# A change to a kernel

A Trainium2 kernel in Tile. Each change is traced through the code before it is run; then its result is given, and at the end why.

## The reference

~~~python
import numpy as np
def setup_inputs():
    B, N = 8, 2176
    return {
        "a": np.random.randn(B, N, N).astype(np.float32),
        "b": np.random.randn(B, N, N).astype(np.float32),
    }
def reference(a, b):
    prod = np.matmul(a, b)
    traces = np.diagonal(prod, axis1=1, axis2=2).sum(axis=-1)
    return traces.astype(np.float32)
import numpy as _np_drawn
_drawn = setup_inputs
def setup_inputs():
    _np_drawn.random.seed(228853995)
    return _drawn()
~~~

## The kernel

This version passes the check below.

~~~python
from contextlib import ExitStack
import concourse.bass as bass
import concourse.tile as tile
from concourse import mybir
from concourse.ordered_engine_set import OrderedEngineSet
from concourse._compat import with_exitstack
class Counted:
    def __init__(self, nc, name):
        self.sem, self.count = nc.alloc_semaphore(name), 0
    def by(self, ins, n=1):
        ins.then_inc(self.sem, n)
        self.count += n
        return self.count
@with_exitstack
def kernel_body(
    ctx: ExitStack,
    tc: tile.TileContext,
    a: bass.AP,
    b: bass.AP,
    out: bass.AP,
):
    nc = tc.nc
    P = 128
    BATCH, N, N2 = a.shape
    assert N == N2 and N % P == 0
    NT = N // P
    SIX, FIVE = 6, 5
    TWICE = 2 * SIX
    assert TWICE + FIVE == NT
    LAST = BATCH - 1
    FIRST = 2
    bf16 = mybir.dt.bfloat16
    f32 = mybir.dt.float32
    MUL, ADD = mybir.AluOpType.mult, mybir.AluOpType.add
    SLOTS = 3
    ON_TENSOR, CLOSE = 4, 6
    SHARE = N - ON_TENSOR * P
    def sbuf(name, shape, dtype):
        return nc.alloc_sbuf_tensor(name, shape, dtype).ap()
    def psum(name, shape):
        return nc.alloc_psum_tensor(name, shape, f32).ap()
    at = sbuf("at", [P, NT, N], bf16)
    a_six = sbuf("a_six", [P, TWICE, N], bf16)
    rows_b = sbuf("rows_b", [P, NT, N], bf16)
    five, b_six = rows_b[:, 0:FIVE, :], rows_b[:, FIVE:, :]
    identity32 = sbuf("identity32", [P, P], f32)
    identity16 = sbuf("identity16", [P, P], bf16)
    ones = sbuf("ones", [P, 1], f32)
    sums = sbuf("sums", [P, 2, BATCH], f32)
    columns = sbuf("columns", [P, BATCH + 2], f32)
    late = sbuf("late", [P, 8], f32)
    diagonal = sbuf("diagonal", [P, P], bf16)
    result = sbuf("result", [P, BATCH], f32)
    slots = [psum(f"aT{k}", [P, 8, P]) for k in range(SLOTS)]
    trace_ps = psum("trace", [P, 4 * P])[:, 0:P]
    total = psum("total", [P, 4 * P])[0:1, 0:BATCH]
    groups = [(0, SIX, FIVE), (SIX * P, SIX, FIVE + SIX), (TWICE * P, FIVE, 0)]
    def tiles_of(rows, start, m):
        words = rows.bitcast(f32)
        dst = at[:, :, start:start + P * m].rearrange("q v (p r) -> q v p r", r=m)
        pairs, singles = [], []
        for first, bm, v in groups:
            if bm % 2 == 0:
                for t in range(bm // 2):
                    pairs.append((v + 2 * t, first // 2 + t, bm // 2))
            else:
                singles += [(v + r, first + r, bm) for r in range(bm)]
        for v, c0, step in pairs:
            yield (
                [(f32, r, words[:, r, c0:c0 + step * (P - 1) + 1:step]) for r in range(m)],
                dst[:, v:v + 2, :, :],
                lambda ps: ps[:, 0:m, :].bitcast(bf16).rearrange("q r (p s) -> q s p r", s=2),
            )
        each = 16 // m
        for at0 in range(0, len(singles), each):
            some = singles[at0:at0 + each]
            yield (
                [
                    (bf16, n * m + r, rows[:, r, c0:c0 + step * (P - 1) + 1:step])
                    for n, (_, c0, step) in enumerate(some) for r in range(m)
                ],
                dst[:, some[0][0]:some[0][0] + len(some), :, :],
                lambda ps, k=len(some): ps.bitcast(bf16).rearrange("q a b -> q (a b)")[
                    :, 0:k * m * P
                ].rearrange("q (n r p) -> q n p r", r=m, p=P),
            )
    six_tiles = [
        t for g in range(2)
        for t in tiles_of(a_six[:, g * SIX:(g + 1) * SIX, :], g * SIX * P, SIX)
    ]
    five_tiles = list(tiles_of(five, TWICE * P, FIVE))
    tiles = five_tiles + six_tiles
    EACH, HEAD = len(tiles), len(five_tiles)
    NECK = HEAD + len(six_tiles) // 2
    on_vector = [n for n in range(EACH) if n % 4 == 3]
    on_scalar = [n for n in range(EACH) if n not in on_vector]
    assert HEAD - 1 in on_vector and on_scalar[-1] == EACH - 1
    UPTO_HEAD = 1 + on_vector.index(HEAD - 1)
    def flat(t):
        return t.rearrange("p r k -> p (r k)")
    def six(src):
        return src[0:TWICE * P, :].rearrange("(g p r) k -> p g (r k)", g=2, r=SIX)
    def rows_of(src, start, m, r0, r1):
        return src[start:start + P * m, :].rearrange("(p r) k -> p (r k)", r=m)[:, r0 * N:r1 * N]
    by_twos = "p (g r) k -> p g (r k)"
    class Piece:
        def __init__(self, v0, v1, lo=0, hi=N):
            self.v0, self.v1, self.lo, self.hi = v0, v1, lo, hi
            start, m, base = next(g for g in groups if g[2] <= v0 < g[2] + g[1])
            r0, r1 = v0 - base, v1 - base
            assert r1 <= m and (v1 - v0 == 1 or (lo, hi) == (0, N))
            self.dst = flat(rows_b[:, v0:v1, :])[:, lo:hi + (v1 - v0 - 1) * N]
            src = b[LAST, start:start + P * m, :].rearrange("(p r) k -> p (r k)", r=m)
            self.src = src[:, r0 * N + lo:(r1 - 1) * N + hi]
    END = NT - 1
    pieces = [
        Piece(0, 5), Piece(5, 9), Piece(9, 11), Piece(11, 13), Piece(13, 14), Piece(14, 15),
        Piece(15, 16), Piece(END, NT, 6 * P, N), Piece(END, NT, 2 * P, 6 * P), Piece(END, NT, 0, 2 * P),
    ]
    whole = [piece for piece in pieces if piece.v1 < NT]
    long, middle, short = pieces[len(whole):]
    def counted(name):
        return Counted(nc, name)
    def semaphore(name):
        return nc.alloc_semaphore(name)
    d_a6, d_a5, d_b6, d_b5 = (counted(f"load_{x}") for x in ("a6", "a5", "b6", "b5"))
    d_a12, d_row = counted("load_a12"), counted("load_row")
    d_late = [counted(f"late{n}") for n in range(len(pieces))]
    zeros, ready, rounded = counted("zeros"), counted("ready"), counted("rounded")
    moved, clear = semaphore("moved"), semaphore("clear")
    for_scalar, for_vector = semaphore("for_scalar"), semaphore("for_vector")
    free = [semaphore(f"free{k}") for k in range(SLOTS)]
    uses = [len(range(k, EACH, SLOTS)) for k in range(SLOTS)]
    landed = semaphore("landed")
    scalar_done, vector_done = counted("scalar_done"), counted("vector_done")
    product, added = counted("product"), counted("added")
    parts, summed, resulted = counted("parts"), counted("summed"), counted("resulted")
    joined = counted("joined")
    stored = counted("stored")
    gp, act, sp, dve, pe = nc.gpsimd, nc.scalar, nc.sync, nc.vector, nc.tensor
    words = flat(b_six[:, 0:2 * FIRST, :].bitcast(f32))
    def fetch(count, dst, src):
        count.by(gp.dma_start(out=dst, in_=src), 16)
    for r, issuer in enumerate((act, sp)):
        load = issuer.dma_start(
            out=words[:, r * N:(r + 1) * N], in_=rows_of(a[0], TWICE * P, FIVE, r, r + 1),
        )
        tc.no_tile_sem_insts.add(load.ins.name)
        d_row.by(load, 16)
    tc.close()
    tc.compile()
    fetch(d_a5, flat(five[:, FIRST:, :]), rows_of(a[0], TWICE * P, FIVE, FIRST, FIVE))
    fetch(d_a6, a_six.rearrange(by_twos, g=2), six(a[0]))
    for k in range(SLOTS):
        sp.sem_inc(free[k], 1 + uses[k])
    sp.sem_inc(clear)
    for n in range(BATCH):
        sp.wait_ge(d_a5.sem, 16 * (n + 1))
        if n == 0:
            sp.wait_ge(rounded.sem, 1)
        sp.sem_inc(moved)
        sp.wait_ge(d_a6.sem, 16 * (n + 1))
        sp.sem_inc(moved)
        if n == LAST:
            sp.wait_ge(d_a12.sem, 16)
        sp.sem_inc(moved)
    for k, piece in enumerate(whole):
        sp.wait_ge(d_late[k].sem, 16)
        sp.sem_inc(landed, piece.v1 - piece.v0)
    for n in range(BATCH):
        if n == 0:
            gp.wait_ge(zeros.sem, 2)
            for t in (identity32, identity16):
                ready.by(gp.affine_select(
                    out=t, in_=t, compare_op=mybir.AluOpType.not_equal, fill=1.0, base=0,
                    pattern=[[-1, P]], channel_multiplier=1,
                ))
        else:
            gp.wait_ge(product.sem, 2 * n - 1)
            fetch(d_a5, flat(five), rows_of(a[n], TWICE * P, FIVE, 0, FIVE))
            gp.wait_ge(scalar_done.sem, n)
            if n < LAST:
                fetch(d_a6, a_six.rearrange(by_twos, g=2), six(a[n]))
            else:
                for g, load in enumerate((d_a6, d_a12)):
                    fetch(
                        load, flat(a_six[:, g * SIX:(g + 1) * SIX, :]),
                        rows_of(a[n], g * SIX * P, SIX, 0, SIX),
                    )
        gp.wait_ge(for_vector, len(on_vector) * n + UPTO_HEAD)
        if n < LAST:
            fetch(d_b5, flat(five), rows_of(b[n], TWICE * P, FIVE, 0, FIVE))
            if n:
                gp.wait_ge(product.sem, 2 * n)
            fetch(d_b6, b_six.rearrange(by_twos, g=2), six(b[n]))
            continue
        for k, piece in enumerate(pieces):
            if k == 1:
                gp.wait_ge(product.sem, 2 * n)
            fetch(d_late[k], piece.dst, piece.src)
    upto = len(whole)
    gp.wait_ge(parts.sem, upto + 1)
    joined.by(gp.tensor_tensor(
        out=sums[:, 0, LAST:], in0=late[:, upto - 1:upto], in1=late[:, upto:upto + 1], op=ADD,
    ))
    gp.wait_ge(joined.sem, 1)
    gp.wait_ge(parts.sem, upto + 2)
    joined.by(gp.tensor_tensor(
        out=columns[:, 0:BATCH], in0=sums[:, 0, :], in1=sums[:, 1, :], op=ADD,
    ))
    act.wait_ge(d_row.sem, 16 * FIRST)
    rounded.by(act.copy(out=flat(five[:, 0:FIRST, :]), in_=words))
    with nc.Fori(0, BATCH, engines=OrderedEngineSet([act.engine])):
        act.wait_ge(clear, 1).then_inc(clear, -1)
        for k, t in enumerate(on_scalar):
            _, dst, view = tiles[t]
            act.wait_ge(for_scalar, 1 + k)
            ins = act.copy(out=dst, in_=view(slots[t % SLOTS]))
            ins.then_inc(free[t % SLOTS] if t != on_scalar[-1] else scalar_done.sem, 1)
        act.wait_ge(for_scalar, len(on_scalar)).then_inc(for_scalar, -len(on_scalar))
    ready.by(dve.memset(ones, 1.0))
    for t in (identity32, identity16):
        zeros.by(dve.memset(t, 0.0))
    zeros.by(dve.memset(diagonal, 0.0))
    dve.memset(sums, 0.0)
    def multiply_reduce(x, y, acc, out=None):
        return dve.tensor_tensor_reduce(
            out=x if out is None else out, in0=x, in1=y, scale=1.0, scalar=0.0,
            op0=MUL, op1=ADD, accum_out=acc,
        )
    once = nc.alloc_register(dve.engine, "once")
    dve.reg_mov(once, 1)
    with nc.Fori(
        0, dve.snap(once, min_val=1, max_val=BATCH), engines=OrderedEngineSet([dve.engine]),
        hint_back_edge=True,
    ):
        for n in range(BATCH):
            for k, t in enumerate(on_vector):
                _, dst, view = tiles[t]
                if k == 0 and n:
                    dve.wait_ge(product.sem, 2 * n).then_inc(clear, 1)
                dve.wait_ge(for_vector, len(on_vector) * n + k + 1)
                ins = dve.tensor_copy(out=dst, in_=view(slots[t % SLOTS]))
                if t != on_vector[-1]:
                    ins.then_inc(free[t % SLOTS], 1)
                else:
                    vector_done.by(ins)
            dve.wait_ge(vector_done.sem, n + 1).then_inc(free[on_vector[-1] % SLOTS], 1)
            dve.wait_ge(scalar_done.sem, n + 1).then_inc(free[on_scalar[-1] % SLOTS], 1)
            if n == LAST:
                continue
            for k, (load, t, v0) in enumerate(((d_b5, five, 0), (d_b6, b_six, FIVE))):
                dve.wait_ge(load.sem, 16 * (n + 1))
                product.by(multiply_reduce(
                    flat(at[:, v0:v0 + t.shape[1], :]), flat(t), sums[:, k, n:n + 1],
                ))
        for k, piece in enumerate(pieces):
            if piece is middle:
                continue
            if piece is whole[-1]:
                dve.wait_ge(parts.sem, k)
                parts.by(dve.reduce_sum(
                    out=late[:, k + 1:k + 2], in_=late[:, 0:k], axis=mybir.AxisListType.X,
                ))
            if piece in whole:
                acc = late[:, k:k + 1]
            else:
                acc = sums[:, 1, LAST:] if piece is long else columns[:, BATCH:BATCH + 1]
            end = piece.hi if piece is short else N - CLOSE * P if piece is long else SHARE
            dve.wait_ge(d_late[k].sem, 16)
            x, y = (t[:, piece.v0:piece.v1, piece.lo:end] for t in (at, rows_b))
            parts.by(multiply_reduce(x, y, acc))
        dve.wait_ge(added.sem, 1)
        parts.by(multiply_reduce(identity32, trace_ps, columns[:, BATCH + 1:], out=diagonal))
        dve.wait_ge(summed.sem, 1)
        resulted.by(dve.tensor_copy(out=result[:1, :], in_=total))
    alone = OrderedEngineSet([pe.engine])
    with nc.Fori(0, 2, engines=alone) as turn:
        fork = nc.cur_bb
        pe.br_eq(turn, 1, on_true="close", on_false="stream")
        with nc.body("close", valid_engines=alone):
            last = on_scalar[-1] % SLOTS
            pe.wait_ge(free[last], 1 + uses[last])
            pe.matmul(trace_ps, diagonal, diagonal, start=True, stop=False)
            x, y = flat(at), flat(rows_b)
            with nc.Fori(SHARE, SHARE + END * N, N, engines=alone) as first:
                pe.wait_ge(landed, 1).then_inc(landed, -1)
                for c in range(ON_TENSOR):
                    block = bass.ds(first + c * P, P)
                    pe.matmul(trace_ps, x[:, block], y[:, block], start=False, stop=False)
            for k, piece in enumerate(pieces):
                if piece in (long, middle):
                    pe.wait_ge(d_late[k].sem, 16)
                    for c in range(N - CLOSE * P if piece is long else piece.lo, piece.hi, P):
                        block = slice(END * N + c, END * N + c + P)
                        ins = pe.matmul(
                            trace_ps, x[:, block], y[:, block],
                            start=False, stop=piece is middle and c + P == piece.hi,
                        )
            added.by(ins)
            pe.br("meet")
        with nc.body("stream", valid_engines=alone):
            pe.wait_ge(ready.sem, 3)
            with nc.Fori(0, BATCH, engines=alone, hint_back_edge=True):
                for n, (moves, _, _) in enumerate(tiles):
                    use, k = divmod(n, SLOTS)
                    ps = slots[k]
                    if n == 0:
                        pe.wait_ge(moved, 1)
                    if use:
                        pe.wait_ge(free[k], 1 + use)
                    else:
                        pe.wait_ge(free[k], 1 + uses[k]).then_inc(free[k], -uses[k])
                    if n == HEAD:
                        pe.wait_ge(moved, 2)
                    elif n == NECK:
                        pe.wait_ge(moved, 3).then_inc(moved, -3)
                    for dtype, place, src in moves:
                        if dtype == f32:
                            last = pe.transpose(ps[:, place, :], src, identity32)
                        else:
                            ps16 = ps.bitcast(bf16).rearrange("q a b -> q (a b)")
                            last = pe.transpose(ps16[:, place * P:(place + 1) * P], src, identity16)
                    last.then_inc(for_vector if n in on_vector else for_scalar, 1)
            pe.br("meet")
        nc.switch_bb("meet", parent=fork)
    pe.wait_ge(joined.sem, 2)
    pe.matmul(total, ones, columns[:, 0:BATCH], start=True, stop=False)
    for k in range(2):
        pe.wait_ge(parts.sem, len(whole) + 3 + k)
        ins = pe.matmul(
            total[:, LAST:], ones, columns[:, BATCH + k:BATCH + k + 1], start=False, stop=k == 1,
        )
    summed.by(ins)
    sp.wait_ge(resulted.sem, 1)
    stored.by(sp.dma_start(
        out=out.rearrange("(a b) -> a b", a=1), in_=result[:1, :],
    ), 16)
    sp.wait_ge(stored.sem, 16)
_INS = ['a', 'b']
_OUTS = [((8,), 'float32')]
def kernel(**inputs):
    import numpy as _np
    import concourse.bacc as _bacc
    import concourse.tile as _tile
    from concourse import mybir as _mybir
    from concourse.bass_utils import run_bass_kernel_spmd as _run
    nc = _bacc.Bacc("TRN2", target_bir_lowering=False, num_devices=1)
    arrays, args = {}, []
    for name in _INS:
        a = _np.ascontiguousarray(inputs[name])
        if a.dtype.kind in "iu":
            a = a.astype(_np.int64)
        arrays[f"in_{name}_dram"] = a
        args.append(nc.dram_tensor(f"in_{name}_dram", a.shape, _mybir.dt.from_np(a.dtype), kind="ExternalInput").ap())
    for i, (shape, dtype) in enumerate(_OUTS):
        dt = _mybir.dt.from_np(_np.dtype(dtype))
        args.append(nc.dram_tensor(f"out_{i}_dram", shape, dt, kind="ExternalOutput").ap())
    with _tile.TileContext(nc) as tc:
        kernel_body(tc, *args)
    r = _run(nc, [arrays], core_ids=[0])
    got = tuple(r.results[0][f"out_{i}_dram"] for i in range(len(_OUTS)))
    return got[0]
~~~

## The check

Each version is built for the chip and then run in the instruction-level simulator with its race detector on. The run must end, and the outputs must be finite and agree with the reference within bounds. A version can fail by a data race, a semaphore race, a deadlock, NaN or inf, wrong values, a read of memory that it has not written, or a refusal by the build. The simulator fills memory that was never written with NaN and refuses most reads of bytes that still belong to an earlier tile. Tile gives a tile its slot at its first write; tiles of one tag take their slots in the order in which the code first writes them, while other ready work may be reordered; a deadlock over slots is found when the kernel is built.

## Change 1, to the kernel above

~~~diff
--- before.py
+++ after.py
@@ -275,6 +275,7 @@
         dve.wait_ge(summed.sem, 1)
         resulted.by(dve.tensor_copy(out=result[:1, :], in_=total))
     alone = OrderedEngineSet([pe.engine])
+    MOSTLY = 12
     with nc.Fori(0, 2, engines=alone) as turn:
         fork = nc.cur_bb
         pe.br_eq(turn, 1, on_true="close", on_false="stream")
@@ -288,16 +289,7 @@
                 for c in range(ON_TENSOR):
                     block = bass.ds(first + c * P, P)
                     pe.matmul(trace_ps, x[:, block], y[:, block], start=False, stop=False)
-            for k, piece in enumerate(pieces):
-                if piece in (long, middle):
-                    pe.wait_ge(d_late[k].sem, 16)
-                    for c in range(N - CLOSE * P if piece is long else piece.lo, piece.hi, P):
-                        block = slice(END * N + c, END * N + c + P)
-                        ins = pe.matmul(
-                            trace_ps, x[:, block], y[:, block],
-                            start=False, stop=piece is middle and c + P == piece.hi,
-                        )
-            added.by(ins)
+            pe.wait_ge(d_late[len(whole)].sem, MOSTLY)
             pe.br("meet")
         with nc.body("stream", valid_engines=alone):
             pe.wait_ge(ready.sem, 3)
@@ -324,6 +316,16 @@
                     last.then_inc(for_vector if n in on_vector else for_scalar, 1)
             pe.br("meet")
         nc.switch_bb("meet", parent=fork)
+    for k, piece in enumerate(pieces):
+        if piece in (long, middle):
+            pe.wait_ge(d_late[k].sem, 16)
+            for c in range(N - CLOSE * P if piece is long else piece.lo, piece.hi, P):
+                block = slice(END * N + c, END * N + c + P)
+                ins = pe.matmul(
+                    trace_ps, x[:, block], y[:, block],
+                    start=False, stop=piece is middle and c + P == piece.hi,
+                )
+    added.by(ins)
     pe.wait_ge(joined.sem, 2)
     pe.matmul(total, ones, columns[:, 0:BATCH], start=True, stop=False)
     for k in range(2):
~~~

### Trace

1. The diff, hunk by hunk.
- Hunk 1 adds the Python constant `MOSTLY = 12`.
- Hunk 2 removes from the "close" body the loop over `long` and `middle` (waits on `d_late[7]` and `d_late[8]` at 16, matmuls into `trace_ps`, `added.by(ins)`). In its place stands `pe.wait_ge(d_late[len(whole)].sem, MOSTLY)`.
- Hunk 3 puts the same loop and `added.by(ins)` after `nc.switch_bb("meet", parent=fork)`, ahead of `pe.wait_ge(joined.sem, 2)`. It touches `at`, `rows_b`, `trace_ps`, `d_late[7]`, `d_late[8]`, `added`.

2. Constants. N = 2176, NT = 17, END = 16, SHARE = 2176 − 512 = 1664, `N - CLOSE * P` = 1408. `pieces` has 10 entries. `whole` keeps those with `v1 < 17`, which is 7 pieces, indices 0 to 6. So `long` = index 7 (columns 768..2176), `middle` = index 8 (256..768), `short` = index 9 (0..256). The new wait is on `d_late[7]`, the semaphore of `long`.

3. Where does "meet" lie? The line `nc.switch_bb("meet", parent=fork)` is indented inside `with nc.Fori(0, 2, engines=alone) as turn:`. The moved `for k, piece in enumerate(pieces):` is indented four spaces, the level of the `with`, so it follows the loop. Does it run twice and add the last row twice, or raise `added` to 2? Turn 0 takes "stream", turn 1 takes "close", the loop exits, and the moved block runs once. `added` reaches 1.

4. The TensorE sequence after the change, by hand:
- turn 0: all transposes, 8 batches;
- turn 1: `pe.wait_ge(free[last], 1 + uses[last])`, the `start=True` matmul of `diagonal`, 16 trips of `first` = 1664, 3840, ..., 1664 + 15·2176 = 34304, four matmuls each;
- the new wait, `d_late[7] >= 12`, then `pe.br("meet")` and the loop exit;
- `d_late[7] >= 16`, matmuls for c = 1408, 1536, ..., 2048 (6 blocks, flat offset 34816 + c);
- `d_late[8] >= 16`, matmuls for c = 256, 384, 512, 640, with `stop` on c + 128 = 768.
The matmuls and their order are those of the old body. The differences are one extra wait and a branch between them.

5. Names in the moved block. `x, y = flat(at), flat(rows_b)` was assigned in the "close" body. Is either rebound before the moved block is traced? The "stream" body binds `n, moves, use, k, ps, dtype, place, src, last, ps16`; none is `x` or `y`. The VectorE rebinding `x, y = (t[:, piece.v0:piece.v1, piece.lo:end] ...)` is traced earlier, before the "close" body. The moved block sets `k`, `piece`, `c`, `block`, `ins` itself, and its slices are static integers with no loop register. The later `for k in range(2)` sets its own `k` and `ins`. Largest index: 34816 + 2048 + 128 = 36992 = 17·2176, exactly the row length.

6. PSUM accumulation. The group on `trace_ps` opens with `start=True` in "close" and continues after the loop. Does anything clear its written-bits in between? The Trainium skill, "PSUM — Partial Sum Buffer", states that only TensorE instructions change these bits and that a first matmul clears them only in its own bank. Between the last `Fori` matmul and the moved ones TensorE runs a wait, a branch and loop control, and no transpose: turn 1 skips "stream". `pe.matmul(total, ..., start=True)` comes after the moved block, and `total` is a separate `[P, 512]` fp32 tensor, a full bank. The sum stays intact.

7. Waits that went with the removed block: `d_late[7] >= 16` and `d_late[8] >= 16`. Both reappear in hunk 3, each directly before the first matmul reading that piece of `rows_b` row 16. The reads of `at` row 16 are ordered by `pe.wait_ge(free[last], 1 + uses[last])`, raised by VectorE after its waits on `vector_done` and `scalar_done` for n = 7; that wait still precedes them in TensorE's stream.

8. The reader of `trace_ps`. `dve.wait_ge(added.sem, 1)` guards `multiply_reduce(identity32, trace_ps, ..., out=diagonal)`. The increment is attached to the last matmul, c = 640, and matmuls complete in program order on TensorE, so all writes to the bank and the read of `diagonal` are done by then.

9. Deadlock? The moved block needs only the two loads, issued by GpSimd after `product >= 14`, with no dependence on `added`. `joined >= 2` needs `parts >= 9`; VectorE gives parts 1 to 6 for pieces 0 to 5, 7 for `reduce_sum`, 8 for piece 6, 9 for `long`, all before its wait on `added`. The wait for 12 is met on the way to 16. No cycle forms.

10. The new wait as a data guard. The Trainium skill, "DMA: Bandwidth & Descriptors", states that a DMA raises its semaphore by one per SDMA engine, that on the GpSimd path all 16 engines post independently, and that only the full 16 means the data has landed. At 12, part of `rows_b[:, 16, 768:2176]` can be stale. Does anything read it under that wait alone? The following instructions are the branch, the loop control and the wait for 16. No byte is read, so no data race follows from it.

11. The new wait as a semaphore operation. `d_late[7]` has one producer, `fetch(d_late[k], piece.dst, piece.src)`, which does `then_inc(sem, 16)` once; `count` goes 0 → 16. Every other wait on it is for 16: VectorE's `dve.wait_ge(d_late[k].sem, 16)` and the moved TensorE wait. Which increments meet `>= 12`? Any 12 of the 16 engine increments, in an order that nothing fixes: engines 0 to 11 on one run, engines 4 to 15 on another. The value 12 is no boundary of a completed transfer. That is a wait that different increments can meet. The later wait for 16 sits in another block and does not change what the first one observes; the first is executed on every run, since turn 1 always takes "close". Against this: only one instruction feeds the semaphore, and a detector that counts the DMA as one increment of 16 would tie the wait to that one DMA. The Trainium skill does not say how the simulator counts it.

12. Weighing. Steps 3 to 9 close: the moved block runs once, with the same operands, waits and accumulation group. The one new operation is `pe.wait_ge(d_late[len(whole)].sem, MOSTLY)`, harmless for data because `pe.wait_ge(d_late[k].sem, 16)` follows before any read, but ambiguous as a wait on a partial DMA count. It is reached on every schedule, late in the run, and no other fault comes before it. The forecast is a semaphore race on `late7`, with a pass as the second possibility if the transfer is counted whole.

Verdict before the run: it fails with a semaphore race (chance of passing: 38 in 100).

### Result

The version failed with a semaphore race.

~~~text
SemaphoreRace: PE (I-516) waits for semaphore $113 late7 >= 12, which can be met part-way through Pool (I-219) (incremented it to 16): on hardware the wait may pass before all of it has landed.
~~~

## Trying a fix

Step 11 found it: PE I-516 is `pe.wait_ge(d_late[len(whole)].sem, MOSTLY)`, and its 12 on `late7` falls inside Pool I-219, the single fetch ending at 16. `MOSTLY = 12` set it off; the repair makes that wait ask for the whole transfer. No other wait uses `MOSTLY`.

~~~diff
--- before.py
+++ after.py
@@ -276,5 +276,5 @@
         resulted.by(dve.tensor_copy(out=result[:1, :], in_=total))
     alone = OrderedEngineSet([pe.engine])
-    MOSTLY = 12
+    MOSTLY = 16
     with nc.Fori(0, 2, engines=alone) as turn:
         fork = nc.cur_bb
~~~

At 16 the wait in "close" can be met only by the complete fetch of `long`, as the later wait on the same semaphore is. The fetch does not depend on `added`, so no cycle arises. The move past "meet" stays, running once with the original operands and order. The remaining risk is a second fault in the moved matmuls or their accumulation group, hidden because the failing run stopped earlier; steps 3 to 9 make it small. Chance of passing: 92 in 100.

The patched version passed the check.

The run confirms that a wait for the full 16 removes the semaphore race, and that no second fault shows in the moved block in the simulator; the patched version was not run on a chip. The patch cures the fault and keeps the move past "meet". It gives up passing the branch before the last engine increments. The constant's name no longer fits its value, and the wait for 16 on `long` in the moved block now repeats this one.

## Why change 1 failed

The Trainium skill, "DMA: Bandwidth & Descriptors", and the message agree on the rule: only the DMA's full count shows that its data has landed. In the original kernel both waits on this semaphore, on VectorE and TensorE, are for the full count.

By the code, only the checker objects: `pe.wait_ge(d_late[k].sem, 16)` after the loop precedes the first TensorE read of `long`, so nothing is read under the partial wait alone.

The trace in hindsight. Step 11 decided it, and its finding holds. The result settles the doubt left open in steps 11 and 12: the simulator does not treat the DMA's increment as indivisible, and the later wait does not excuse the earlier one. Steps 3 to 9 cleared the moved block; the patched version keeps that block unchanged and passes, which agrees with them for the simulator.

To carry over. When a change adds a wait on a semaphore that a DMA increments, compare the waited value with the counts that the semaphore holds once whole DMAs have completed; in this kernel they are multiples of 16, and `late7` has only one, 16. A wait that can be met part-way through a DMA's increment, such as the wait for 12 here, is reported as a semaphore race even when a wait for the full count follows before any read.
